# A change to a kernel

A Trainium2 kernel in Tile. Each change is traced through the code before it is run; then its result is given, and at the end why.

## The inputs

From the reference program:

~~~python
D_MODEL = 1024
BATCH = 1
SEQ = 1024
DEPTH = 2
DEC_BATCH = 8
DEC_SEQ = 1
PAST_LEN = 8192
PAGE_SIZE = 128
N_MIXERS = 2
N_RET_LAYERS = (DEPTH + 1) // 2
N_MLP_LAYERS = DEPTH // 2
RET_HEADS = 4
RET_DK = D_MODEL // RET_HEADS
RET_DV = 2 * RET_DK
RET_QKW = RET_HEADS * RET_DK
RET_VW = RET_HEADS * RET_DV
RET_CHUNK = 128
ROPE_BASE = 10000.0
MLP_WIDTH = 2 * D_MODEL
MLP_GROUPS = 8
MLP_GW = MLP_WIDTH // MLP_GROUPS
MLP_CHUNK = 128
ALPHA = (2 * DEPTH) ** 0.25
BETA = (8 * DEPTH) ** -0.25
LN_EPS = 1e-5
kernel_name = 'retnet_gmlp_interleaved_step'
_first_inputs = setup_inputs
_narrow_inputs = setup_inputs
~~~

The reference program's inputs, by name, type and shape:

~~~text
x_prompt: float32 [1, 1024, 1024]
x_sample: float32 [8, 1, 1024]
state_ret: float32 [1, 8, 4, 256, 512]
ln_gain: float32 [2, 1024]
ln_bias: float32 [2, 1024]
w_in_ret: float32 [1, 1024, 6144]
gn_gain_ret: float32 [1, 2048]
w_out_ret: float32 [1, 2048, 1024]
w_in_mlp: float32 [1, 1024, 6144]
ln_gain_mlp: float32 [1, 2048]
ln_bias_mlp: float32 [1, 2048]
w_spatial: float32 [1, 8, 128, 128]
b_spatial: float32 [1, 8, 128]
w_out_mlp: float32 [1, 2048, 1024]
~~~

## The kernel

This version passes the check below. Parts that the changes do not touch are left out, as marked.

~~~python
import math
from contextlib import ExitStack
import numpy as np
import concourse.bass as bass
import concourse.tile as tile
from concourse import mybir
from concourse._compat import with_exitstack
from concourse.masks import make_identity
F32 = mybir.dt.float32
F32R = mybir.dt.float32r
AF = mybir.ActivationFunctionType
ALU = mybir.AluOpType
PSUM = bass.MemoryType.PSUM
DRAM = bass.MemoryType.DRAM
D = 1024
SEQ = 1024
NB = 8
T = SEQ + NB
H = 4
DV = 512
KT = 8
TB = SEQ // 128
CH = 256
NCH = SEQ // CH
GR = 8
MW = 2048
PAST = 8192
# ... lines 28 to 34 stand in the diff
    nc = tc.nc
# ... lines 36 to 42 stand in the diff
    dram = ctx.enter_context(tc.tile_pool(name="dram", bufs=1, space=DRAM))
    def S(name, shape=(128, T), dt=F32):
        return big.tile(list(shape), dt, tag="s", name=name)
    def PS(name):
# ... lines 47 to 58 stand in the diff
    for _ in range(8):
        pe.transpose(warm[:, :128], ident, ident)
    mhalf = const.tile([128, 8], F32, name="mhalf")
    pool.memset(mhalf, -0.5)
    gneg = const.tile([128, 2 * H], F32, name="gneg")
    epsg = const.tile([128, 2 * H], F32, name="epsg")
    gng = const.tile([128, 16], F32, name="gng")
    bsp = const.tile([128, GR], F32, name="bsp")
    w00 = const.tile([NB, GR], F32, name="w00")
    b00 = const.tile([NB, GR], F32, name="b00")
    xd = const.tile([128, KT, 16], F32R, name="xd")
# ... lines 70 to 77 left out
    mdT = const.tile([128, 16, NB], F32, name="mdT")
    vst = const.tile([128, TB, GR, 6], F32, name="vst")
    vmv = const.tile([128, TB, 2], F32, name="vmv")
    vrs = const.tile([128, TB], F32, name="vrs")
# ... lines 82 to 87 left out
    gv_s = [dram.tile([128, TB, 256], F32, name=f"gv_s{g}") for g in range(GR)]
    y_s = [dram.tile([128, 4, SEQ], F32, name=f"y_s{q}") for q in range(4)]
    raw, W = {}, {}
    NP = a["w"].shape[0]
    def wload(p):
        if p >= NP:
            return
        for half in range(2):
            wload_half(p, half)
# ... lines 97 to 100 left out
    def wsplit(p, part, eng=dve):
        if p >= NP:
            return
        half, lo = divmod(part, 2)
        src = raw[p][half]
        if lo == 0:
            t = S(f"wh{p}_{half}", (128, 1024), F32R)
            act.copy(t, src)
            W.setdefault(p, []).append([t])
        else:
            t = S(f"wl{p}_{half}", (128, 1024), F32R)
# ... lines 112 to 118 stand in the diff
        for fn in todo:
            fn()
    def stream_step(p, g):
        run_later()
        if p in PAIRS:
            if g in (0, 2):
                wload(p + 2 + g // 2)
# ... lines 126 to 143 left out
        if 1 <= g <= 4 and p + 1 not in HOLD_SPLIT:
            wsplit(p + 1, g - 1)
    def wk(p, kt, n_kt_half, cols):
        half, k = divmod(kt, n_kt_half)
        hh, ll = W[p][half]
        return hh[:, k * cols:(k + 1) * cols], ll[:, k * cols:(k + 1) * cols]
    def fm_piece(p, xh, xl, evac, kt_outer=False, per_group=None):
        def one(ps, kt, blk, c):
# ... lines 152 to 158 stand in the diff
                per_group(kt)
                for c in range(3):
                    for b in range(2):
                        one(pss[c, b], kt, b, c)
            for c in range(3):
                evac(c, pss[c, 0], pss[c, 1])
            return
        for c in range(3):
# ... lines 167 to 175 left out
            evac(c, pss[0], pss[1])
    def tm_piece(p, xh, xl, xdec, evac, evac_dec, hook=None):
        n = 512 if p in PAIRS else 256
        def wt(kt):
            return wk(p + kt // 4, kt % 4, 2, 512) if p in PAIRS else wk(p, kt, 4, 256)
        for i in range(TB):
            stream_step(p, i)
            ps = PS(f"tm{p}_{i}")
# ... lines 184 to 190 stand in the diff
        ps = PS(f"tmd{p}")
        for kt in range(KT):
            wh, wl = wt(kt)
            mm(ps[:16, :n], xdec[:, kt, :], wh, kt == 0, False)
            mm(ps[:16, :n], xdec[:, kt, :], wl, False, kt == KT - 1)
        evac_dec(ps)
    def dec_fold(ps, n, name, then):
        t16 = small.tile([16, 512], F32, tag="t16", bufs=1, name=f"t16{name}")
# ... lines 199 to 202 left out
        def add():
            dve.tensor_tensor(r8[:, :n], t16[:8, :n], t8[:, :n], ALU.add)
            then(r8)
        later.append(add)
    def rstd_of(var, eps, np_, n, name):
        t = small.tile([128, 8], F32, tag="rs_t", name=f"rst{name}")
        r = small.tile([128, 8], F32, tag="rs_r", name=f"rsr{name}")
        if isinstance(eps, float):
            dve.tensor_scalar(t[:np_, :n], var, eps, None, ALU.add)
        else:
# ... lines 213 to 220 stand in the diff
    w0 = S("wr0_0", (128, 1024))
    w0h, w0l = S("wh0_0", (128, 1024), F32R), S("wl0_0", (128, 1024), F32R)
    raw[0], W[0] = [w0], [[w0h, w0l]]
    def xload(kt, k=1):
        xr[kt] = S(f"xr{kt}")
        for cs in cuts(T, k):
            sp.dma_start(xr[kt][:, cs], a["xT"][kt][:, cs])
    def w0load(kt):
        cs = slice(kt * 256, (kt + 1) * 256)
        sp.dma_start(w0[:, cs], a["w"][0, 0][:, cs])
    def w0split(kt):
        cs = slice(kt * 256, (kt + 1) * 256)
# ... lines 233 to 242 left out
    for kt in range(3, KT):
        xload(kt)
    cos, sin = S("cos"), S("sin")
    def xsplit(kt):
        if kt < 4:
# ... lines 248 to 255 stand in the diff
        if kt == 3:
            wload(1)
            sp.dma_start(cos, a["cos"])
            sp.dma_start(sin, a["sin"])
            sp.dma_start(gneg, a["gneg"])
            sp.dma_start(epsg, a["epsg"])
            sp.dma_start(gng, a["gng"])
            sp.dma_start(bsp, a["bsp"])
# ... lines 264 to 269 left out
    def rotary(p, h, is_k):
        st = {}
        def evac(c, p1, p2):
# ... lines 273 to 276 left out
            sl = slice(c * CW, (c + 1) * CW)
# ... lines 278 to 285 left out
            def dec():
                for b, t in enumerate((o1, o2)):
                    sp.dma_start(qk_s[h][:, 2 * is_k + b, :], t[:, :SEQ])
                    td = t[:, SEQ:T]
                    if is_k:
                        pool.tensor_scalar(kd_dec[:, h, b, :], td, 1.0 / 16.0, None, ALU.mult)
                    else:
                        pool.tensor_copy(qd_dec[:, h, b, :], td)
# ... lines 294 to 296 left out
        st = {}
        def evac(i, ps):
            if i % 2 == 0:
                st["t"] = S(f"v{p}_{i}", (128, 2, DV))
            t = st["t"]
            act.activation(t[:, i % 2, :], ps, AF.Copy, scale=gneg[:, 2 * h + i % 2:2 * h + i % 2 + 1])
            if i % 2 == 1:
                sp.dma_start(v_s[h][:, i - 1:i + 1, :], t)
        def dec(ps):
            dec_fold(ps, DV, f"v{p}", lambda r: sp.dma_start(vd_s[h], r))
        return evac, dec
    def g_evac(p, h, part):
        st = {}
        def evac(c, p1, p2):
            if c == 0:
                st["t"] = (S(f"g{p}_0"), S(f"g{p}_1"))
            sl = slice(c * CW, (c + 1) * CW)
            for b, ps in enumerate((p1, p2)):
                t = st["t"][b]
                act.activation(t[:, sl], ps[:, :CW], AF.Silu)
                if c == 2:
                    sp.dma_start(g_s[h][:, 2 * part + b, :], t[:, :SEQ])
                    act.copy(gd[:, 4 * h + 2 * part + b, :], t[:, SEQ:T])
# ... lines 320 to 354 left out
        hl = U[n]["hl"] = S(f"dhl{n}", (128, 2, DV), F32R)
# ... lines 356 to 361 left out
        hl = U.pop(n)["hl"]
# ... lines 363 to 375 left out
    def dec_norm(h):
        st = small.tile([128, 2, 6], F32, tag="st", bufs=4, name=f"dst{h}")
        mv = small.tile([128, 2, 2], F32, tag="mv", bufs=3, name=f"dmv{h}")
        ps = dec_ps.pop(h)[:NB, :]
        dve.bn_stats(st[:NB, 0, :], ps)
        dve.bn_aggr(mv[:NB, 0, :], st[:NB, 0, :])
        rs = rstd_of(mv[:NB, 0, 1:2], EPS, NB, 1, f"d{h}")
# ... lines 383 to 387 left out
    def dec_y(h, r):
        ps = PS(f"dyt{h}")
        for e in range(4):
            pe.transpose(ps[:, e * NB:(e + 1) * NB], r[:, e * 128:(e + 1) * 128], ident[:NB, :NB])
        for e in range(4):
            eb = 4 * h + e
            dve.tensor_scalar(ydT[:, eb, :], ps[:, e * NB:(e + 1) * NB], gng[:, eb:eb + 1], None, ALU.mult)
    def dec_gate():
# ... lines 396 to 402 stand in the diff
        if n >= NS:
            return
        h, c = divmod(n, NCH)
        r = R[n]
        r["qk"] = S(f"qk{n}", (128, 4, CH))
        r["v"] = S(f"vv{n}", (128, 2, DV))
        r["g"] = S(f"gg{n}", (128, 4, CH))
# ... lines 410 to 412 left out
    def r_split(n):
# ... lines 414 to 416 left out
        for k in ("qk", "v"):
            hh = S(f"{k}h{n}", (128, 1024), F32R)
            ll = S(f"{k}l{n}", (128, 1024), F32R)
            src = r[k].rearrange("p a b -> p (a b)")
# ... lines 421 to 428 left out
        ps = PS(f"kt{n}")
# ... lines 430 to 441 left out
        hh, ll = r["qkh"], r["qkl"]
# ... lines 443 to 498 left out
        sh, sl = r["s"]
# ... lines 500 to 503 left out
    def r_stat(n):
# ... lines 505 to 508 left out
        st = small.tile([128, 2, 6], F32, tag="st", bufs=4, name=f"st{n}")
# ... lines 510 to 515 left out
    def r_on(n):
# ... lines 517 to 519 left out
        rs = r["rs"]
# ... lines 521 to 523 left out
        for ib in range(2):
            act.activation(on[:, ib, :], r["o"][ib], AF.Identity, bias=nb[:, ib:ib + 1], scale=rs[:, ib:ib + 1])
        r["on"] = on
    def r_y(n):
        if n < 0:
            return
# ... lines 530 to 535 stand in the diff
                for ib in range(2):
                    pe.transpose(ps[:, e * CH + ib * 128:e * CH + (ib + 1) * 128],
# ... lines 538 to 544 stand in the diff
        def __init__(self, p0, ysrc, yload, ydec, xres, xdres, layer):
            self.p0, self.ysrc, self.yload, self.ydec = p0, ysrc, yload, ydec
            self.xres, self.xdres, self.layer = xres, xdres, layer
            self.st = {}
            self.pre, self.yhl, self.dps, self.L = {}, {}, [], {}
        def ysplit(self, q, t2):
            if q > 3:
                return
            src = self.ysrc(q, t2)
            hh = S(f"yh{self.p0}_{q}_{t2}", (128, 4, 256), F32R)
            ll = S(f"yl{self.p0}_{q}_{t2}", (128, 4, 256), F32R)
            act.copy(hh, src)
            (pool if t2 % 2 else dve).tensor_tensor(ll, src, f(hh), ALU.subtract)
            self.yhl[q, t2] = (hh, ll)
        def pre_load(self, tb):
            if tb < TB:
                t = self.pre[tb] = S(f"pre{self.p0}_{tb}", (128, D))
                sp.dma_start(t, self.xres[tb * 128:(tb + 1) * 128, :])
            elif tb == TB:
                t = self.pre[tb] = S(f"pred{self.p0}", (NB, D))
                sp.dma_start(t, self.xdres)
        def group(self, q, n, tb):
            pp = self.p0 + 2 * q + n
            ps = PS(f"op{pp}_{tb}")
            hh, ll = self.yhl[q, tb // 2]
            sl = slice((tb % 2) * 128, (tb % 2) * 128 + 128)
            for k in range(4):
                wh, wl = wk(pp, k, 2, 512)
                mm3(ps, hh[:, k, sl], ll[:, k, sl], wh, wl, k == 0, k == 3)
            dst = self.pre[tb][:, n * 512:(n + 1) * 512]
# ... lines 575 to 594 left out
                self.st[tb] = small.tile([128, 2, 6], F32, tag="st", bufs=4, name=f"lst{self.p0}_{tb}")
# ... lines 596 to 602 left out
        def ln_apply(self, tb, fin, cuts=1):
# ... lines 604 to 617 left out
        def run(self, fin, extra, last, early=None):
# ... lines 619 to 652 left out
            for tb in range(TB):
# ... lines 654 to 664 left out
                elif tb == TB - 1:
                    add = self.ln_apply(tb - 1, fin)
# ... lines 667 to 672 left out
                if tb == 2:
                    for i in range(2):
                        self.ln_half(TB, i)
                    self.ln_stats(TB)
                if tb == 3:
                    self.ln_apply(TB, fin)(pool)
    x1 = {"pend": []}
    x1d = const.tile([128, KT, 16], F32R, name="x1d")
# ... lines 681 to 710 stand in the diff
        if tb == 7:
            x1_transpose()
        if tb == 0:
            wload(32)
        if tb == 5:
            wload(33)
# ... lines 717 to 723 stand in the diff
            if p >= 5:
                if p == 5 and g == 0:
                    dec_load(0)
                if p in PAIRS:
                    if g % 2:
                        dec_step(2 * (p - 5) + g // 2)
                elif g in (1, 4):
# ... lines 731 to 739 left out
                    r_split(1)
        return hook
    p = 0
    for h in range(H):
# ... lines 744 to 751 stand in the diff
        ev, dec = v_evac(p, h)
        tm_piece(p, xh, xl, xd, ev, dec, hook=dhook(p))
        p += 2
    for h in range(H):
# ... lines 756 to 762 stand in the diff
        pool.affine_select(out=ms, in_=ms, pattern=[[1, ms.shape[-1]]], compare_op=ALU.is_ge, fill=0.0, base=0,
                           channel_multiplier=-1)
    r_pre(0)
    r_load(2)
    for n in range(NS):
        run_later()
# ... lines 769 to 786 left out
        if n == NS - 1:
            for t2 in range(4):
                outb.ysplit(0, t2)
            outb.pre_load(0)
            outb.pre_load(1)
    r_stat(NS - 1)
    r_on(NS - 1)
    def r_last(q, n, tb):
        if q == 0 and n == 0 and tb == 3:
# ... lines 796 to 829 stand in the diff
        dmv = small.tile([128, 2, 2], F32, tag="dmv4", bufs=1, name="vdmv")
        for i in range(4):
            dve.bn_stats(dst[:NB, i, :], vd[i // 2][:, (i % 2) * 512:(i % 2 + 1) * 512])
        dve.bn_aggr(dmv[:NB, 0, :], dst[:NB, :, :])
        VD["m"] = dmv
        drs = rstd_of(dmv[:NB, 0, 1:2], EPS, NB, 1, "vd")
        VD["r"] = small.tile([128, 8], F32, tag="drs4", bufs=1, name="vdrs")
        dve.tensor_copy(VD["r"][:NB, 0:1], drs[:NB, 0:1])
    def vd_load(i):
        gb = S(f"vdg{i}", (NB, 1024))
        bb = S(f"vdb{i}", (NB, 1024))
        sl = slice(i * 1024, (i + 1) * 1024)
        sp.dma_start(gb, a["mlng"][0, sl].partition_broadcast(NB))
        sp.dma_start(bb, a["mlnb"][0, sl].partition_broadcast(NB))
        VD[i] = (gb, bb)
    def vd_norm(i):
        gb, bb = VD[i]
        sl = slice(i * 1024, (i + 1) * 1024)
        t = vd[i]
        dve.scalar_tensor_tensor(t, t, VD["m"][:NB, 0, 0:1], gb, ALU.subtract, ALU.mult)
        dve.scalar_tensor_tensor(t, t, VD["r"][:NB, 0:1], bb, ALU.mult, ALU.add)
        sp.dma_start(o["mv"][:, sl], t)
        m = VD["d", i] = S(f"md{i}", (NB, 1024))
        for g in range(4):
            cs = slice(g * 256, (g + 1) * 256)
            gg = 4 * i + g
            dve.tensor_scalar(m[:, cs], t[:, cs], w00[:, gg:gg + 1], b00[:, gg:gg + 1], ALU.mult, ALU.add)
    def vd_tr(i):
        m = VD["d", i]
        ps = PS(f"md{i}")
        for k in range(8):
            pe.transpose(ps[:, k * NB:(k + 1) * NB], m[:, k * 128:(k + 1) * 128], ident[:NB, :NB])
        act.copy(mdT[:, 8 * i:8 * i + 8, :], ps[:, :8 * NB].rearrange("p (k t) -> p k t", k=8))
    y1d = const.tile([128, 16, 16], F32R, name="y1d")
    G = [dict() for _ in range(GR + 2)]
    def s_load(g):
        if g >= GR:
            return
        G[g]["v"] = []
        for half in range(2):
            t = S(f"lv{g}_{half}", (128, 4, 256))
            sp.dma_start(t, gv_s[g][:, half * 4:half * 4 + 4, :])
            G[g]["v"].append(t)
        gbw = S(f"gbw{g}", (128, 640))
        gt, bt, wr = gbw[:, 0:256], gbw[:, 256:512], gbw[:, 512:640]
        sp.dma_start(gt, a["mlng"][0, g * 256:(g + 1) * 256].partition_broadcast(128))
        sp.dma_start(bt, a["mlnb"][0, g * 256:(g + 1) * 256].partition_broadcast(128))
        sp.dma_start(wr, a["wsT"][g])
        G[g].update(gt=gt, bt=bt, wr=wr)
    def s_prep(g, part):
# ... lines 880 to 882 left out
        if part == 0:
# ... lines 884 to 887 left out
            wl = small.tile([128, 128], F32R, tag="wsl", name=f"wsl{g}")
# ... lines 889 to 892 left out
        half, sub = divmod(part, 2)
# ... lines 894 to 898 left out
        if sub == 1:
            hh = S(f"vh{g}_{half}", (128, 4, 256), F32R)
            ll = S(f"vl{g}_{half}", (128, 4, 256), F32R)
# ... lines 902 to 904 left out
    def s_mix(g):
        q = G[g]
        wh, wl = q["w"]
        q["m"] = []
        for half in range(2):
            hh, ll = q["vhl"][half]
            t = S(f"mx{g}_{half}", (128, 4, 256))
            for c in range(2):
                ps = PS(f"mx{g}_{half}_{c}")
                mm3(ps, wh, wl, hh[:, 2 * c:2 * c + 2, :], ll[:, 2 * c:2 * c + 2, :], True, True)
                act.activation(t[:, 2 * c:2 * c + 2, :], ps.rearrange("p (a b) -> p a b", a=2), AF.Identity,
                               bias=bsp[:, g:g + 1])
            q["m"].append(t)
# ... lines 918 to 945 stand in the diff
            return
# ... lines 947 to 1000 stand in the diff
    def fin_c(tb, t, cs):
        sp.dma_start(o["ys"] if tb == TB else o["yp"][tb * 128:(tb + 1) * 128, cs], t[:, cs] if tb < TB else t)
    outc.run(fin_c, lambda tb: None, True, last_y)
def _arrays(inp):
    c = np.ascontiguousarray
    x = np.asarray(inp["x_prompt"]).reshape(SEQ, D)
    xs = np.asarray(inp["x_sample"]).reshape(NB, D)
    xt = np.concatenate([x, xs], axis=0).T.reshape(KT, 128, T)
    def w_in(w):
        n = w.shape[1] // 256
        return w.reshape(2, 4, 128, n, 256).transpose(3, 0, 2, 1, 4).reshape(n, 2, 128, 1024)
    def w_out(w):
        return w.reshape(4, 2, 2, 128, 2, 512).transpose(0, 4, 1, 3, 2, 5).reshape(8, 2, 128, 1024)
# ... lines 1014 to 1019 stand in the diff
    order = []
    for h in range(H):
# ... lines 1022 to 1032 stand in the diff
    inv = np.power(10000.0, (-np.arange(half, dtype=np.float32) / np.float32(half)).astype(np.float64)).astype(np.float32)
    pos = np.concatenate([np.arange(SEQ), np.full(NB, PAST)]).astype(np.float32)
    ang = (pos[None, :] * inv[:, None]).astype(np.float32).astype(np.float64)
    j = np.arange(128, dtype=np.float64)
    gneg = np.zeros((128, 2 * H), np.float32)
    epsg = np.zeros((128, 2 * H), np.float32)
# ... lines 1039 to 1042 left out
    ws = np.asarray(inp["w_spatial"])[0]
    bs = np.asarray(inp["b_spatial"])[0]
    return {
# ... lines 1046 to 1049 left out
        "mlng": c(np.asarray(inp["ln_gain_mlp"])), "mlnb": c(np.asarray(inp["ln_bias_mlp"])),
        "ws": c(ws), "wsT": c(ws.transpose(0, 2, 1)), "bsr": c(bs), "bsp": c(bs.T),
        "cos": np.cos(ang).astype(np.float32), "sin": np.sin(ang).astype(np.float32),
        "gneg": gneg, "epsg": epsg,
    }
_OUT = {"yp": (SEQ, D), "ys": (NB, D), "rp": (H, 256, DV), "rs": (NB, H, 256, DV), "mv": (NB, MW)}
def kernel(**inputs):
# ... lines 1057 to 1063 stand in the diff
        retnet_gmlp_step(tc, a, o)
    r = run_bass_kernel_spmd(nc, [{"in_" + k: v for k, v in arrays.items()}], core_ids=[0]).results[0]
    return (r["out_yp"].reshape(1, SEQ, D), r["out_ys"].reshape(NB, 1, D), r["out_rp"].reshape(1, 1, H, 256, DV),
            r["out_rs"].reshape(1, NB, H, 256, DV), r["out_mv"].reshape(1, NB, 1, MW))
~~~

## The check

Each version is built for the chip and then run in the instruction-level simulator with its race detector on. The run must end, and the outputs must be finite and agree with the reference within bounds. A version can fail by a data race, a semaphore race, a deadlock, NaN or inf, wrong values, a read of memory that it has not written, or a refusal by the build. The simulator fills memory that was never written with NaN and refuses most reads of bytes that still belong to an earlier tile. Tile gives a tile its slot at its first write; tiles of one tag take their slots in the order in which the code first writes them, while other ready work may be reordered; a deadlock over slots is found when the kernel is built. The race detector takes semaphore waits and drains, with what follows from them, as order. Queue order serves between TensorE's matmuls and transposes, except in the row-tile case below; on another engine it does not order a compute instruction's write after an earlier compute instruction's read, whatever the distance. It also counts as data races, when nothing orders them, two engines on one PSUM bank and 32-partition quadrant, reads included; two matmuls from different row tiles of one tiling mode into one bank and quadrant; and two Pool instructions in which different Q7 cores both read or both write the same 16 partitions, the cores being counted from each operand's start partition. A wait on an engine's compute instruction covers its earlier compute instructions. Most reads of SBUF or PSUM bytes last written under another tensor's name are refused, padding included.

## Change 1, to the kernel above

~~~diff
--- before.py
+++ after.py
@@ -28,7 +28,8 @@
 ALPHA = 4.0 ** 0.25
 EPS = 1e-5
 CW = 344
-NSLOT = 31
+HT = T // 2
+NSLOT = 48
 GAMMA = [1.0 - 2.0 ** (-5.0 - h) for h in range(H)]
 @with_exitstack
 def retnet_gmlp_step(ctx: ExitStack, tc: tile.TileContext, a, o):
@@ -36,7 +37,6 @@
     act, dve, pool, pe, sp = nc.scalar, nc.vector, nc.gpsimd, nc.tensor, nc.sync
     ctx.enter_context(tc.manual_schedule())
     const = ctx.enter_context(tc.tile_pool(name="const", bufs=1))
-    xp = ctx.enter_context(tc.tile_pool(name="xp", bufs=2))
     big = ctx.enter_context(tc.tile_pool(name="big", bufs=NSLOT))
     small = ctx.enter_context(tc.tile_pool(name="small", bufs=2))
     psp = ctx.enter_context(tc.tile_pool(name="psp", bufs=8, space=PSUM))
@@ -47,12 +47,12 @@
         return psp.tile([128, 512], F32, tag="ps", name=name)
     def f(ap):
         return ap.bitcast(F32)
-    def mm(out, lhs, rhs, start, stop):
-        pe.matmul(out, lhs, rhs, start=start, stop=stop)
-    def mm3(out, lh, ll, rh, rl, start, stop):
-        mm(out, lh, rh, start, False)
-        mm(out, lh, rl, False, False)
-        mm(out, ll, rh, False, stop)
+    def mm(out, lhs, rhs, start, stop, skip=False):
+        pe.matmul(out, lhs, rhs, start=start, stop=stop, skip_group_check=skip)
+    def mm3(out, lh, ll, rh, rl, start, stop, skip=False):
+        mm(out, lh, rh, start, False, skip)
+        mm(out, lh, rl, False, False, skip)
+        mm(out, ll, rh, False, stop, skip)
     ident = const.tile([128, 128], F32, name="ident")
     make_identity(nc, ident)
     warm = psp.tile([128, 512], F32, tag="ps", name="warm")
@@ -112,7 +112,7 @@
             eng.tensor_tensor(t, src, f(W[p][half][0]), ALU.subtract)
             W[p][half].append(t)
     HOLD_LOAD, HOLD_SPLIT = (24, 25, 31, 32, 33, 63), (24, 31, 32, 63)
-    PAIRS = (2, 6, 10, 14, 34, 36, 38)
+    PAIRS = (2, 6, 10, 14)
     later = []
     def run_later():
         todo, later[:] = later[:], []
@@ -152,7 +152,7 @@
             wh, wl = wk(p, kt, 4, 256)
             wh, wl = wh[:, blk * 128:blk * 128 + 128], wl[:, blk * 128:blk * 128 + 128]
             sl = slice(c * CW, (c + 1) * CW)
-            mm3(ps[:, :CW], wh, wl, xh[:, kt, sl], xl[:, kt, sl], kt == 0, kt == KT - 1)
+            mm3(ps[:, :CW], wh, wl, xh[kt][:, sl], xl[kt][:, sl], kt == 0, kt == KT - 1)
         if kt_outer:
             pss = {(c, b): PS(f"fm{p}_{c}_{b}") for c in range(3) for b in range(2)}
             for kt in range(KT):
@@ -184,7 +184,7 @@
             sl = slice(i * 128, (i + 1) * 128)
             for kt in range(KT):
                 wh, wl = wt(kt)
-                mm3(ps[:, :n], xh[:, kt, sl], xl[:, kt, sl], wh, wl, kt == 0, kt == KT - 1)
+                mm3(ps[:, :n], xh[kt][:, sl], xl[kt][:, sl], wh, wl, kt == 0, kt == KT - 1)
             evac(i, ps)
             if hook:
                 hook(i)
@@ -213,8 +213,8 @@
             dve.tensor_tensor(t[:np_, :n], var, eps, ALU.add)
         pool.tensor_tensor(r[:np_, :n], t[:np_, :n], mhalf[:np_, :n], ALU.pow)
         return r
-    xh = xp.tile([128, KT, T], F32R, tag="x", name="xh")
-    xl = xp.tile([128, KT, T], F32R, tag="x", name="xl")
+    xh = [S(f"xh{kt}", (128, T), F32R) for kt in range(KT)]
+    xl = [S(f"xl{kt}", (128, T), F32R) for kt in range(KT)]
     xr = {}
     def cuts(n, k):
         return [slice(i * (n // k), (i + 1) * (n // k)) for i in range(k)]
@@ -248,8 +248,8 @@
             w0split(kt)
         eng = dve if kt % 2 == 0 or kt == 1 else pool
         for cs in cuts(T, 3 if kt == 0 else 1):
-            act.copy(xh[:, kt, cs], xr[kt][:, cs])
-            eng.tensor_tensor(xl[:, kt, cs], xr[kt][:, cs], f(xh[:, kt, cs]), ALU.subtract)
+            act.copy(xh[kt][:, cs], xr[kt][:, cs])
+            eng.tensor_tensor(xl[kt][:, cs], xr[kt][:, cs], f(xh[kt][:, cs]), ALU.subtract)
         if kt == 2:
             for part in (2, 3):
                 wsplit(0, part)
@@ -396,7 +396,7 @@
         dve.tensor_tensor(ydT, ydT, gd, ALU.mult)
         dve.tensor_copy(yd[:, :, 0:8], ydT)
         dve.tensor_tensor(yd[:, :, 8:16], ydT, f(yd[:, :, 0:8]), ALU.subtract)
-    yT, RC = [], {}
+    yT, RC = {}, {}
     NS = H * NCH
     R = [dict() for _ in range(NS + 3)]
     def r_load(n):
@@ -530,6 +530,7 @@
         h, c = divmod(n, NCH)
         r = R[n]
         on = r["on"]
+        yT[h, c] = S(f"yT{h}_{c}", (128, 4, CH))
         for ep in range(2):
             ps = PS(f"y{n}_{ep}")
             for e in range(2):
@@ -538,7 +539,7 @@
                                  on[:, ib, (2 * ep + e) * 128:(2 * ep + e + 1) * 128], ident)
             for e in range(2):
                 eb = 4 * h + 2 * ep + e
-                dve.scalar_tensor_tensor(yT[eb // 8][:, eb % 8, c * CH:(c + 1) * CH], ps[:, e * CH:(e + 1) * CH],
+                dve.scalar_tensor_tensor(yT[eb // 4, c][:, eb % 4, :], ps[:, e * CH:(e + 1) * CH],
                                          gng[:, eb:eb + 1], r["g"][:, 2 * ep + e, :], ALU.mult, ALU.mult)
         r.clear()
     class OutProj:
@@ -681,30 +682,66 @@
     def fin_b(tb, t, cs):
         sp.dma_start(x1_s[tb] if tb < TB else x1d_s, t)
         x1["pend"].append((tb, t))
+    X, XR = {}, {}
+    def x_cells(d, key, name, dt):
+        d[key] = [S(f"{name}_{kp}", (128, 2, HT), dt) for kp in range(2)]
+        return d[key]
+    def x_op(key, kt, sl):
+        hh, ll = X[key]
+        return hh[kt // 2][:, kt % 2, sl], ll[kt // 2][:, kt % 2, sl]
+    def x1_half(i):
+        for j in range(2):
+            x_cells(XR, (i, j), f"x1r{i}{j}", F32)
+            X[f"a{i}{j}"] = [[S(f"x1{n}{i}{j}_{kp}", (128, 2, HT), F32R) for kp in range(2)] for n in "hl"]
     def x1_transpose():
         tb, t = x1["pend"].pop(0)
-        if "h" not in x1:
-            x1["h"] = xp.tile([128, KT, T], F32R, tag="x", name="x1h")
-            x1["l"] = xp.tile([128, KT, T], F32R, tag="x", name="x1l")
+        if tb in (0, 4):
+            x1_half(tb // 4)
         if tb == TB:
             ps = PS("xtd")
             for k in range(KT):
                 pe.transpose(ps[:, k * NB:(k + 1) * NB], t[:, k * 128:(k + 1) * 128], ident[:NB, :NB])
             pk = ps[:, :KT * NB].rearrange("p (k t) -> p k t", k=KT)
-            act.copy(x1["h"][:, :, SEQ:T], pk)
-            dve.tensor_tensor(x1["l"][:, :, SEQ:T], pk, f(x1["h"][:, :, SEQ:T]), ALU.subtract)
-            dve.tensor_copy(x1d[:, :, 0:8], f(x1["h"][:, :, SEQ:T]))
-            dve.tensor_copy(x1d[:, :, 8:16], f(x1["l"][:, :, SEQ:T]))
-            return
-        for half in range(2):
-            ps = PS(f"xt{tb}_{half}")
+            xdr = x1["d"] = small.tile([128, KT, NB], F32, tag="xdr", bufs=1, name="xdr")
+            act.copy(xdr, pk)
+            act.copy(x1d[:, :, 0:8], pk)
+            dve.tensor_tensor(x1d[:, :, 8:16], pk, f(x1d[:, :, 0:8]), ALU.subtract)
+            return
+        i, col = tb // 4, (tb % 4) * 128
+        sl = slice(col, col + 128)
+        for j in range(2):
+            ps = PS(f"xt{tb}_{j}")
             for k in range(4):
-                pe.transpose(ps[:, k * 128:(k + 1) * 128], t[:, (half * 4 + k) * 128:(half * 4 + k + 1) * 128], ident)
-            sl = slice(tb * 128, (tb + 1) * 128)
-            k4 = slice(half * 4, half * 4 + 4)
-            p4 = ps.rearrange("p (k t) -> p k t", k=4)
-            act.copy(x1["h"][:, k4, sl], p4)
-            dve.tensor_tensor(x1["l"][:, k4, sl], p4, f(x1["h"][:, k4, sl]), ALU.subtract)
+                pe.transpose(ps[:, k * 128:(k + 1) * 128], t[:, (j * 4 + k) * 128:(j * 4 + k + 1) * 128], ident)
+            hh, ll = X[f"a{i}{j}"]
+            for kp in range(2):
+                p2 = ps[:, kp * 256:kp * 256 + 256].rearrange("p (k t) -> p k t", k=2)
+                act.copy(hh[kp][:, :, sl], p2)
+                dve.tensor_tensor(ll[kp][:, :, sl], p2, f(hh[kp][:, :, sl]), ALU.subtract)
+                act.copy(XR[i, j][kp][:, :, sl], p2)
+    def x1_dec(i):
+        sl, ds = slice(HT - 4, HT), slice(4 * i, 4 * i + 4)
+        for j in range(2):
+            for kp in range(2):
+                k2 = slice(4 * j + 2 * kp, 4 * j + 2 * kp + 2)
+                pool.tensor_copy(XR[i, j][kp][:, :, sl], x1["d"][:, k2, ds])
+                if (i, j) != (1, 0):
+                    hh, ll = X[f"a{i}{j}"]
+                    pool.tensor_copy(hh[kp][:, :, sl], f(x1d[:, k2, ds]))
+                    pool.tensor_copy(ll[kp][:, :, sl], f(x1d[:, k2, 8 + 4 * i:12 + 4 * i]))
+    def x1_sum(key, part):
+        kp, sub = divmod(part, 2)
+        dst, in0, in1, op = {"s1": ((1, 0), (1, 0), (1, 1), ALU.add), "s2": ((1, 0), (1, 0), (0, 0), ALU.subtract),
+                             "s3": ((0, 0), (1, 1), (1, 0), ALU.subtract),
+                             "s4": ((0, 1), (0, 1), (1, 0), ALU.subtract)}[key]
+        if part == 0:
+            X[key] = [[S(f"x{key}{n}_{k}", (128, 2, HT), F32R) for k in range(2)] for n in "hl"]
+        r = XR[dst][kp]
+        if sub == 0:
+            dve.tensor_tensor(r, XR[in0][kp], XR[in1][kp], op)
+            act.copy(X[key][0][kp], r)
+        else:
+            dve.tensor_tensor(X[key][1][kp], r, f(X[key][0][kp]), ALU.subtract)
     def extra_b(tb):
         if tb >= 3:
             x1_transpose()
@@ -717,7 +754,7 @@
         if 2 <= tb <= 5:
             wsplit(32, tb - 2, eng=pool)
     def ysrc_b(q, t2):
-        return yT[q // 2][:, (q % 2) * 4:(q % 2) * 4 + 4, t2 * 256:(t2 + 1) * 256]
+        return yT.pop((q, t2))
     outb = OutProj(24, ysrc_b, lambda q, t2: None, yd, a["x"], a["xs"], 0)
     def dhook(p):
         def hook(g):
@@ -744,8 +781,9 @@
         for which in range(2):
             if p == 0:
                 fm_piece(p, xh, xl, rotary(p, h, which), kt_outer=True, per_group=xsplit)
-                dve.tensor_copy(xd[:, :, 0:8], f(xh[:, :, SEQ:T]))
-                dve.tensor_copy(xd[:, :, 8:16], f(xl[:, :, SEQ:T]))
+                for kt in range(KT):
+                    dve.tensor_copy(xd[:, kt, 0:8], f(xh[kt][:, SEQ:T]))
+                    dve.tensor_copy(xd[:, kt, 8:16], f(xl[kt][:, SEQ:T]))
             else:
                 fm_piece(p, xh, xl, rotary(p, h, which), per_group=dhook(p))
             p += 1
@@ -756,7 +794,6 @@
         for part in range(2):
             fm_piece(p, xh, xl, g_evac(p, h, part), per_group=dhook(p))
             p += 1
-    yT.extend(xp.tile([128, KT, T], F32, tag="x", name=f"yT{i}") for i in range(2))
     mask = RC["mask"] = S("mask", (128, 384))
     pool.memset(mask, 1.0)
     for ms in (mask[:, :CH], mask[:, CH:]):
@@ -796,34 +833,244 @@
             r_y(NS - 1)
     outb.run(fin_b, extra_b, False, r_last)
     vd = [S(f"vd{i}", (NB, 1024)) for i in range(2)]
-    def gv_evac(g, ng):
-        st = {}
-        n = 4 // ng
-        def evac(i, ps):
-            if i % n == 0:
-                st["t"] = S(f"gv{g}_{i}", (128, n, ng, 256))
-            t = st["t"]
-            act.activation(t[:, i % n], ps[:, :ng * 256].rearrange("p (a b) -> p a b", a=ng), AF.Gelu)
-            for k in range(ng):
-                dve.bn_stats(vst[:, i, g + k, :], t[:, i % n, k, :])
-            if i % n == n - 1:
-                for k in range(ng):
-                    sp.dma_start(gv_s[g + k][:, i - n + 1:i + 1, :], t[:, :, k, :])
+    def gv_dec(g, w):
         def dec(ps):
-            w = ng * 256
             dec_fold(ps, w, f"gv{g}", lambda r: act.activation(
                 vd[g // 4][:, (g % 4) * 256:(g % 4) * 256 + w], r[:, :w], AF.Gelu))
-        return evac, dec
-    def hook_x1(i):
-        if i in (1, 2, 4):
+        return dec
+    def gv_evac(g):
+        st = {}
+        def evac(i, ps):
+            if i % 4 == 0:
+                st["t"] = S(f"gv{g}_{i}", (128, 4, 256))
+            t = st["t"]
+            act.activation(t[:, i % 4], ps[:, :256], AF.Gelu)
+            dve.bn_stats(vst[:, i, g, :], t[:, i % 4, :])
+            if i % 4 == 3:
+                sp.dma_start(gv_s[g][:, i - 3:i + 1, :], t)
+        return evac
+    def tm_plain(p, g, hook):
+        evac = gv_evac(g)
+        for i in range(TB):
+            hook(i)
+            ps = PS(f"tm{p}_{i}")
+            for kt in range(KT):
+                xs = x_op(f"a{i // 4}{kt // 4}", kt % 4, slice((i % 4) * 128, (i % 4) * 128 + 128))
+                mm3(ps[:, :256], *xs, *wk(p, kt, 4, 256), kt == 0, kt == KT - 1)
+            evac(i, ps)
+            run_later()
+        ps = PS(f"tmd{p}")
+        for kt in range(KT):
+            for n, w in enumerate(wk(p, kt, 4, 256)):
+                mm(ps[:16, :256], x1d[:, kt, :], w, kt == 0 and n == 0, kt == KT - 1 and n == 1)
+        gv_dec(g, 256)(ps)
+    PRODUCTS = ("p5", "p1", "p3", "p6", "p2", "p7", "p4")
+    XKEY = {"p5": "s1", "p1": "a00", "p3": "s4", "p6": "s2", "p2": "a01", "p7": "s3", "p4": "a11"}
+    OUT = {"p5": (1, 1), "p1": (0, 0), "p3": (0, 1), "p6": (0, 1), "p2": (0, 0), "p7": (1, 1), "p4": (1, 0)}
+    BANK = {"p5": "c", "p3": "c", "p2": "b", "p1": "a", "p6": "a", "p7": "a", "p4": "a"}
+    def products(units):
+        seq = []
+        for n, u in enumerate(units):
+            own = [(u, k) for k in PRODUCTS]
+            if n:
+                seq.insert(len(seq) - 1, own.pop(0))
+            seq += own
+        return seq
+    class Unit:
+        FIRST = ("p5", "p1", "p2")
+        def __init__(self, p, n):
+            self.p, self.n, self.ps, self.op, self.q = p, n, {}, {}, {}
+        def low(self, k, src):
+            h, l = self.op[k]
+            dve.tensor_tensor(l, src, f(h), ALU.subtract)
+    class TmUnit(Unit):
+        STEPS, PARTS = 4, ((0,), (1,), (2,), ())
+        def load(self):
+            self.b = {}
+            for j, n in ((0, 1), (0, 0), (1, 1), (1, 0)):
+                t = self.b[j, n] = S(f"wr{self.p}_{j}{n}", (128, 1024))
+                sp.dma_start(t, a["w"][self.p + n, j])
+        def prep(self, k, part):
+            b = self.b
+            if part == 0:
+                if k == "p5":
+                    b["t1"] = S(f"wt{self.p}_1", (128, 1024))
+                    dve.tensor_tensor(b["t1"], b[0, 1], b[0, 0], ALU.subtract)
+                if k == "p3":
+                    b["t3"] = S(f"wt{self.p}_3", (128, 1024))
+                    dve.tensor_tensor(b["t3"], b[1, 1], b[0, 1], ALU.subtract)
+                if k == "p6":
+                    dve.tensor_tensor(b[0, 1], b[1, 1], b["t1"], ALU.subtract)
+                if k == "p4":
+                    dve.tensor_tensor(b[1, 0], b[1, 0], b[0, 1], ALU.subtract)
+            src = b[{"p5": "t1", "p1": (0, 0), "p3": (1, 1), "p6": (0, 1), "p2": (1, 0), "p7": "t3", "p4": (1, 0)}[k]]
+            if part == 1:
+                self.op[k] = [S(f"w{n}{self.p}_{k}", (128, 1024), F32R) for n in "hl"]
+                act.copy(self.op[k][0], src)
+            if part == 2:
+                self.low(k, src)
+        def step(self, k, i):
+            ch, first = BANK[k], k in self.FIRST
+            if first and i % 2 == 0:
+                self.ps[ch, i // 2] = PS(f"tm{self.p}{ch}_{i // 2}")
+            ps = self.ps[ch, i // 2]
+            wh, wl = self.op[k]
+            sl = slice(i * 128, i * 128 + 128)
+            out = ps[:, (i % 2) * 256:(i % 2) * 256 + 256]
+            for kt in range(4):
+                ws = slice(kt * 256, kt * 256 + 256)
+                mm3(out, *x_op(XKEY[k], kt, sl), wh[:, ws], wl[:, ws], first and kt == 0 and i % 2 == 0, kt == 3,
+                    skip=not first or i % 2 == 1)
+            if i % 2:
+                self.evac(k, i // 2, ps)
+            if i == 3:
+                self.dec(k)
+        def cell(self, i, n):
+            if (i, n) not in self.q:
+                self.q[i, n] = S(f"gv{self.n}_{i}{n}", (128, 4, 256))
+            return self.q[i, n]
+        def evac(self, k, h, ps):
+            i, n = OUT[k]
+            t = self.cell(i, n)[:, 2 * h:2 * h + 2, :]
+            p2 = ps.rearrange("p (a b) -> p a b", a=2)
+            if k in ("p5", "p1", "p3"):
+                act.copy(t, p2)
+                return
+            if k == "p4":
+                act.activation(t, p2, AF.Gelu)
+            else:
+                dve.tensor_tensor(t, t, p2, ALU.add)
+            if h == 1:
+                later.append(lambda: self.out(i, n, k != "p4"))
+        def out(self, i, n, gelu):
+            t = self.cell(i, n)
+            if gelu:
+                act.activation(t, t, AF.Gelu)
+            def stats():
+                for b in range(4):
+                    dve.bn_stats(vst[:, 4 * i + b, self.n + n, :], t[:, b, :])
+                sp.dma_start(gv_s[self.n + n][:, 4 * i:4 * i + 4, :], t)
+            later.append(stats)
+        def dec(self, k):
+            where = {"p5": ((0, 1),), "p1": ((0, 0), (0, 1)), "p3": ((1, 1),), "p2": ((1, 0),)}.get(k, ())
+            if k == "p5":
+                self.dps = PS(f"tmd{self.p}")
+            for j, n in where:
+                out = self.dps[:16, n * 256:n * 256 + 256]
+                start = k == "p5"
+                for kt in range(4):
+                    ws = slice(kt * 256, kt * 256 + 256)
+                    for m, w in enumerate(self.op[k]):
+                        mm(out, x1d[:, 4 * j + kt, :], w[:, ws], start and kt == 0 and m == 0,
+                           kt == 3 and m == 1, skip=not start)
+            if k == "p2":
+                gv_dec(self.n, 512)(self.dps)
+    class FmUnit(Unit):
+        STEPS, PARTS = 2, ((0, 1), (2, 3))
+        BY_DMA = ("p5", "p6", "p7", "p4")
+        def load(self):
+            self.b = {}
+            for j in range(2):
+                t = S(f"wr{self.p}_{j}", (128, 2, 512))
+                sp.dma_start(t, a["w"][self.p, j])
+                for n in range(2):
+                    self.b[j, n] = t[:, n, :]
+        def prep(self, k, part):
+            b = self.b
+            if part == 0:
+                if k == "p5":
+                    t = S(f"wt{self.p}_1", (128, 2, 512))
+                    b["t1"], b["t3"] = t[:, 0, :], t[:, 1, :]
+                    dve.tensor_tensor(b["t1"], b[0, 1], b[0, 0], ALU.subtract)
+                    dve.tensor_tensor(b["t3"], b[1, 1], b[0, 1], ALU.subtract)
+                if k == "p6":
+                    dve.tensor_tensor(b[0, 1], b[1, 1], b["t1"], ALU.subtract)
+                if k == "p4":
+                    dve.tensor_tensor(b[1, 0], b[1, 0], b[0, 1], ALU.subtract)
+            src = b[{"p5": "t1", "p1": (0, 0), "p3": (1, 1), "p6": (0, 1), "p2": (1, 0), "p7": "t3", "p4": (1, 0)}[k]]
+            if part == 1:
+                t = S(f"w{self.p}_{k}", (128, 2, 512), F32R)
+                self.op[k] = t[:, 0, :], t[:, 1, :]
+                act.copy(t[:, 0, :], src)
+            if part == 2:
+                if k in self.BY_DMA:
+                    act.mul(self.op[k][1], src, -1.0)
+                else:
+                    self.low(k, src)
+            if part == 3 and k in self.BY_DMA:
+                pool.dma_start(self.op[k][1], src, accum_op=ALU.add)
+        def step(self, k, c):
+            ch, first = BANK[k], k in self.FIRST
+            if first:
+                self.ps[ch, c] = PS(f"fm{self.p}{ch}_{c}")
+            ps = self.ps[ch, c][:, :258]
+            wh, wl = self.op[k]
+            sl = slice(c * 258, c * 258 + 258)
+            for kt in range(4):
+                ws = slice(kt * 128, kt * 128 + 128)
+                mm3(ps, wh[:, ws], wl[:, ws], *x_op(XKEY[k], kt, sl), first and kt == 0, kt == 3, skip=not first)
+            i, n = OUT[k]
+            if k == "p5":
+                if c == 0:
+                    self.q = [S(f"{s}{self.n}") for s in "us"]
+            t = self.q[n][:, i * HT + c * 258:i * HT + c * 258 + 258]
+            if k in ("p5", "p1", "p3"):
+                act.copy(t, ps)
+            elif k == "p4":
+                act.activation(t, ps, AF.Gelu)
+            else:
+                dve.tensor_tensor(t, t, ps, ALU.add)
+            if c == 1:
+                u, s = self.q
+                if k == "p7" and self.n % 2:
+                    later.append(lambda: act.activation(s, s, AF.Silu))
+                if k == "p4":
+                    def out():
+                        act.activation(u[:, :HT], u[:, :HT], AF.Gelu)
+                        if self.n % 2 == 0:
+                            act.activation(s, s, AF.Silu)
+                        later.append(lambda: dve.tensor_tensor(u, u, s, ALU.mult))
+                    later.append(out)
+    def hook_x1(s):
+        if s in (1, 2, 4):
             x1_transpose()
-    for g, ng in ((0, 1), (1, 1), (2, 2), (4, 2), (6, 2)):
-        ev, dec = gv_evac(g, ng)
-        tm_piece(32 + g, x1["h"], x1["l"], x1d, ev, dec, hook=hook_x1 if g == 0 else None)
-    for tb in range(TB):
-        dve.bn_aggr(vmv[:, tb, :], vst[:, tb, :, :])
-    rs = rstd_of(vmv[:, :, 1], EPS, 128, 8, "v")
-    dve.tensor_copy(vrs, rs)
+        if s == 5:
+            x1_dec(0)
+            x1_dec(1)
+        if 6 <= s < 14:
+            e = s - 6
+            for part in (2 * (e % 2), 2 * (e % 2) + 1):
+                x1_sum(("s1", "s2", "s3", "s4")[e // 2], part)
+        if 1 <= s <= 4:
+            wsplit(33, s - 1)
+    tms = [TmUnit(34 + 2 * m, 2 + 2 * m) for m in range(3)]
+    fms = [FmUnit(40 + fb, fb) for fb in range(2 * GR)]
+    LEAD, LOAD = 8, 16
+    seq = products(tms + fms)
+    first, at, n = {}, {}, 16
+    for u, k in seq:
+        first[u, k] = n
+        n += u.STEPS
+    for (u, k), n in first.items():
+        if k == "p5":
+            at.setdefault(n - LOAD, []).append(u.load)
+        for m, parts in enumerate(u.PARTS):
+            for part in parts:
+                at.setdefault(n - LEAD + m, []).append(lambda u=u, k=k, part=part: u.prep(k, part))
+    def before(s):
+        run_later()
+        for fn in at.pop(s, ()):
+            fn()
+    def hook_plain(s):
+        before(s)
+        hook_x1(s)
+    for g in range(2):
+        tm_plain(32 + g, g, lambda i, g=g: hook_plain(8 * g + i))
+    def v_stats():
+        for tb in range(TB):
+            dve.bn_aggr(vmv[:, tb, :], vst[:, tb, :, :])
+        rs = rstd_of(vmv[:, :, 1], EPS, 128, 8, "v")
+        later.append(lambda: later.append(lambda: dve.tensor_copy(vrs, rs)))
     VD = {}
     def vd_stats():
         dst = small.tile([128, 4, 6], F32, tag="dst4", bufs=1, name="vdst")
@@ -918,28 +1165,21 @@
     def s_y(g, blk):
         q = G[g]
         fb = 2 * g + blk
-        ug = q["u"][blk]
+        ug = fms[fb].q[0]
         for half in range(2):
             ps = PS(f"yt{g}_{blk}_{half}")
             for k in range(4):
                 pe.transpose(ps[:, k * 128:(k + 1) * 128], q["m"][half][:, k, blk * 128:(blk + 1) * 128], ident)
             if half == 0:
-                q["yt"] = S(f"yy{g}_{blk}", (128, 1024))
-            y = q["yt"]
-            dve.tensor_tensor(y[:, half * 512:(half + 1) * 512], ps, ug[:, half * 512:(half + 1) * 512], ALU.mult)
-        sp.dma_start(y_s[fb // 4][:, fb % 4, :], q["yt"])
+                y = q["yt"] = S(f"yy{g}_{blk}", (128, 1024))
+            dve.tensor_tensor(y[:, half * 512:(half + 1) * 512], ps, ug[:, half * HT:half * HT + 512], ALU.mult)
+        sp.dma_start(y_s[fb // 4][:, fb % 4, :], y)
         t = small.tile([128, NB], F32, tag="ydt", name=f"ydt{fb}")
-        dve.tensor_tensor(t, mdT[:, fb, :], ug[:, SEQ:T], ALU.mult)
+        ugd = ug.rearrange("p (i t) -> p i t", i=2)[:, :, 512:HT]
+        dve.tensor_tensor(t.rearrange("p (i t) -> p i t", i=2), mdT[:, fb, :].rearrange("p (i t) -> p i t", i=2), ugd,
+                          ALU.mult)
         dve.tensor_copy(y1d[:, fb, 0:8], t)
         dve.tensor_tensor(y1d[:, fb, 8:16], t, f(y1d[:, fb, 0:8]), ALU.subtract)
-    def ug_evac(g, func, key):
-        def evac(c, p1, p2):
-            if c == 0:
-                G[g][key] = (S(f"{key}{g}_0"), S(f"{key}{g}_1"))
-            sl = slice(c * CW, (c + 1) * CW)
-            for b, ps in enumerate((p1, p2)):
-                act.activation(G[g][key][b][:, sl], ps[:, :CW], func)
-        return evac
     YC = {}
     def yload_c(q, t2):
         if q > 3:
@@ -947,54 +1187,73 @@
         t = YC[q, t2] = S(f"ly{q}_{t2}", (128, 4, 256))
         sp.dma_start(t, y_s[q][:, :, t2 * 256:(t2 + 1) * 256])
     outc = OutProj(56, lambda q, t2: YC.pop((q, t2)), yload_c, y1d, x1_s.rearrange("t p d -> (t p) d"), x1d_s, 1)
-    s_load(0)
-    for g in range(GR):
-        def hook_u(i, g=g):
-            if g == 0:
-                if 2 <= i <= 5:
-                    s_prep(0, i - 2)
-                if i == 5:
-                    s_load(1)
-            else:
-                if i == 0:
+    def hook_c2(fb, o):
+        g, odd = divmod(fb, 2)
+        if fb == 0:
+            if o == 0:
+                s_load(0)
+            if o == 2:
+                vd_load(0)
+            if o == 4:
+                vd_stats()
+                vd_load(1)
+            if o == 6:
+                v_stats()
+            if o in (7, 9):
+                vd_norm((o - 7) // 2)
+            if o == 11:
+                vd_tr(0)
+            if o == 13:
+                vd_tr(1)
+        if g == 0:
+            if fb == 0 and o in (8, 10, 12):
+                s_prep(0, (o - 8) // 2)
+            if (fb, o) == (1, 0):
+                s_prep(0, 3)
+            if (fb, o) == (1, 2):
+                s_mix(0)
+                s_load(1)
+            if odd and o in (6, 8, 10, 12):
+                s_prep(1, (o - 6) // 2)
+        else:
+            if not odd:
+                if o == 2:
+                    s_mix(g)
+                if o == 3:
                     s_load(g + 1)
-                if g == 1 and i == 1:
-                    vd_tr(0)
-                    vd_tr(1)
-                if i == 3:
-                    s_y(g - 1, 0)
-                if i == 5:
-                    s_y(g - 1, 1)
-                    G[g - 1].clear()
-        def hook_g(i, g=g):
-            if i == 0:
-                s_mix(g)
-            if g == 0:
-                if i == 0:
-                    vd_load(0)
-                    vd_load(1)
-                if i == 1:
-                    vd_stats()
-                if i in (3, 4):
-                    vd_norm(i - 3)
-            if g < GR - 1:
-                if i >= 2:
-                    s_prep(g + 1, i - 2)
-            else:
-                if i in (0, 2):
-                    yload_c(0, i)
-                    yload_c(0, i + 1)
-                if i in (1, 3):
-                    outc.ysplit(0, i - 1)
-                    outc.ysplit(0, i)
-                if i == 4:
-                    outc.pre_load(0)
-                    outc.pre_load(1)
-        fm_piece(40 + 2 * g, x1["h"], x1["l"], ug_evac(g, AF.Gelu, "u"), per_group=hook_u)
-        fm_piece(41 + 2 * g, x1["h"], x1["l"], ug_evac(g, AF.Silu, "s"), per_group=hook_g)
-        for b in range(2):
-            u, s_ = G[g]["u"][b], G[g]["s"][b]
-            pool.tensor_tensor(u, u, s_, ALU.mult)
+                if o in (8, 11):
+                    s_prep(g + 1, (o - 8) // 3)
+            elif o in (2, 5):
+                s_prep(g + 1, 2 + (o - 2) // 3)
+        if o == 7 and fb:
+            s_y((fb - 1) // 2, (fb - 1) % 2)
+        if fb == 2 * GR - 1:
+            if o == 4:
+                wload(56)
+            if o in (6, 7, 8, 9):
+                wsplit(56, o - 6)
+                yload_c(0, o - 6)
+            if o == 10:
+                wload(57)
+            if 10 <= o < 14:
+                outc.ysplit(0, o - 10)
+            if o == 13:
+                outc.pre_load(0)
+                outc.pre_load(1)
+    period = {}
+    for fb in range(2 * GR):
+        end = first[fms[fb + 1], "p5"] if fb + 1 < 2 * GR else first[fms[fb], "p5"] + 18
+        for s in range(first[fms[fb], "p5"], end):
+            period[s] = fb, s - first[fms[fb], "p5"]
+    for u, k in seq:
+        for i in range(u.STEPS):
+            s = first[u, k] + i
+            before(s)
+            if s in period:
+                hook_c2(*period[s])
+            u.step(k, i)
+    for _ in range(4):
+        run_later()
     def last_y(q, n, tb):
         if q == 0 and n == 0 and tb in (2, 4):
             s_y(GR - 1, tb // 2 - 1)
@@ -1014,6 +1273,9 @@
     def w_pair(w):
         n = w.shape[1] // 512
         return w.reshape(2, 2, 2, 128, n, 512).transpose(4, 0, 1, 3, 2, 5).reshape(2 * n, 2, 128, 1024)
+    def w_both(u, g):
+        w = np.stack([u.reshape(2, 4, 128, 16, 128), g.reshape(2, 4, 128, 16, 128)])
+        return w.transpose(4, 1, 3, 0, 2, 5).reshape(16, 2, 128, 1024)
     a0 = w_in(np.asarray(inp["w_in_ret"])[0])
     q, k, g = a0[0:4], a0[4:8], a0[16:24]
     v = w_pair(np.asarray(inp["w_in_ret"])[0][:, 2 * D:2 * D + MW])
@@ -1022,11 +1284,10 @@
         order += [q[h], k[h], v[2 * h], v[2 * h + 1]]
     order += list(g)
     a1 = w_in(np.asarray(inp["w_in_mlp"])[0])
-    u, v, g = a1[0:8], a1[8:16], a1[16:24]
+    v = a1[8:16]
     order += list(w_out(np.asarray(inp["w_out_ret"])[0]))
-    order += list(v[:2]) + list(w_pair(np.asarray(inp["w_in_mlp"])[0][:, MW + 512:2 * MW]))
-    for i in range(8):
-        order += [u[i], g[i]]
+    order += list(v)
+    order += list(w_both(np.asarray(inp["w_in_mlp"])[0][:, :MW], np.asarray(inp["w_in_mlp"])[0][:, 2 * MW:]))
     order += list(w_out(np.asarray(inp["w_out_mlp"])[0]))
     w = np.stack(order)
     half = 128
@@ -1057,7 +1318,7 @@
     import concourse.bacc as bacc
     from concourse.bass_utils import run_bass_kernel_spmd
     arrays = _arrays(inputs)
-    nc = bacc.Bacc("TRN2", target_bir_lowering=False, num_devices=1)
+    nc = bacc.Bacc("TRN2", target_bir_lowering=False, num_devices=1, dynamic_dma_scratch_size=4096)
     a = {k: nc.dram_tensor("in_" + k, v.shape, F32, kind="ExternalInput").ap() for k, v in arrays.items()}
     o = {k: nc.dram_tensor("out_" + k, s, F32, kind="ExternalOutput").ap() for k, s in _OUT.items()}
     with tile.TileContext(nc) as tc:
~~~

### Trace

1. The diff in order.
   - `NSLOT` goes from 31 to 48, `HT = 516`, and pool `xp` is removed.
   - `mm`/`mm3` gain `skip`. `PAIRS` loses 34, 36 and 38.
   - `xh`/`xl` become 16 tag-"s" tiles. `yT` becomes 16 tiles keyed (h, c).
   - x1 is stored as quarter cells `X`/`XR`, with sums s1 to s4.
   - `gv_evac` is split. `TmUnit` and `FmUnit` do seven products per 2x2 block, with banks a, b and c and a decode bank.
   - Hooks move to `before`, `later`, `at` and `period`. `s_y` reads `fms[fb].q[0]`.
   - Weight packing uses `w_both`. `dynamic_dma_scratch_size=4096`.

2. Space. The old pools took 31·4128 + 2·8·4128 = 194016 bytes per partition. The new "s" pool takes 48·4128 = 198144, plus 256 for `xdr`. Growth is 4384 bytes. The Trainium skill (SBUF) gives 16 KiB of DMA scratch taken out of 224 KiB, and the change asks for 4 KiB there, which gives back 12288. This closes.

3. Are the seven products right? s1 = a10+a11, s2 = s1-a00, s3 = a11-s2 = a00-a10, s4 = a01-s2. On the weight side t1 = b01-b00, t3 = b11-b01, T2 = b11-t1, and p4 uses b10-T2.
   - Bank c holds p5, then p5+p3. Bank a holds p1, p1+p6, +p7, +p4. Bank b holds p2.
   - (0,1) = p5+p3+p1+p6, (1,1) = p5+(p1+p6+p7), (0,0) = p1+p2, (1,0) = bank a after p4. All four blocks are right.

4. Does a second region of one bank lose its partial sum? In `TmUnit.step` the start flag is `first and kt == 0 and i % 2 == 0`. For i=0 the bank's bits are cleared. For i=1 columns 256:512 have clear bits, so the first matmul overwrites. The Trainium skill (PSUM) states this per-bank clearing. The decode bank starts once at p5 on columns 256:512, and columns 0:256 then overwrite at p1. Closed.

5. Decode sums: A0(b01-b00) + A0·b00 + A1·b11 for n=1, and A0·b00 + A1·b10 for n=0. These are correct. `gv_dec(self.n, 512)` runs at p2, the last contribution.

6. x1 columns 512:516. `x1_dec` at s=5 writes XR for all four and a00, a01 and a11. a10 is read only by `tm_plain`, at columns up to 511. The sums start at s=6. Closed.

7. Slots near s=13, counting by first write: 16 a-cells, 12 for s1 to s3, XR (1,0) and (0,1) kp1 = 2, s4 kp0 = 2, `vd0` 1, W[33] 4, wr34 4, wt 1, p5 operands 2, gv 1, p1 high 1. That is 46, and s4 kp1 adds 2, making 48. The XR pair is then released. It just fits, and no waiting cycle shows.

8. `FmUnit` low parts. `act.mul(..., -1.0)` rounds to minus the high part, and `pool.dma_start(..., accum_op=ALU.add)` adds src, giving src minus high. The DMA is on the GpSimd queue, where the Trainium skill (DMA) allows cast and accumulate. The weight load writes `t` of (128, 2, 512) from a [128, 1024] source. The element counts agree; whether the builder takes the shapes is not shown.

9. Schedule numbers. Tm unit 0 has p5 at 16, p1 at 20, p3 24, p6 28, p2 32, p7 36, unit 1 p5 at 40, and unit 0 p4 at 44. Unit 1 has p1 at 48 and p7 at 64. Unit 2 has p5 at 68, p1 at 76 and p7 at 92. Then `fms[0]` p5 takes 96 and 97, and unit 2 p4 takes 98 to 101. `period` sets o = s - 96, so unit 2 p4 runs at o = 2, 3, 4, 5.

10. Are all `vst` entries written before `v_stats` reads them? The loop body is `before(s)`, `hook_c2`, `u.step`.
   - o=5: `u.step("p4", 3)` evacuates h=1, and `later.append(lambda: self.out(...))` queues the output.
   - o=6: `before` runs `run_later`. It takes the list with `todo, later[:] = later[:], []`, then calls `out`. `out` only does `later.append(stats)`, which lands in the new list. Next `hook_c2(0, 6)` calls `v_stats()`, which immediately emits `dve.bn_aggr(vmv[:, tb, :], vst[:, tb, :, :])` for tb 0 to 7.
   - o=7: `before` runs `stats`, which emits `dve.bn_stats(vst[:, 4 * i + b, self.n + n, :], ...)`.
   
   For unit 2 p4, OUT is (1, 0) and n is 6, so `stats` writes `vst[:, 4..7, 6, :]`. `tm_plain` writes g = 0 and 1 only, and the other units write their own g. Nothing printed writes those entries earlier. The four aggregations for tb 4 to 7 are emitted ahead of their only writer.

11. Could dependency tracking mend it? It follows the order of the code. The later `bn_stats` becomes a write after the read, so the read still comes first. `vst` is a const tile with its own storage, so the bytes were never written. Lines 82 to 87 are left out, and a fill there is not shown.

12. Consequence. `rstd_of(vmv[:, :, 1], ...)` takes the result, `vrs` is copied at o=8, and `s_prep(0, 0)` at o=8 uses it for the prompt's normalisation, which reaches `yp`.

13. Other places. `s_y(fb-1)` at o=7 follows p4 at o=2 and 3, `out` at 4 and the product at 5, so it is in order. `s_y(7, 0)` is issued at fb=15 and again in `last_y` with the same values, so it is harmless. `vd_stats` at o=4 follows unit 2 p2 (88 to 91), so it is closed.

14. Weighing. The algebra, banks and slot count hold. The one certain fault is step 10: on every schedule `bn_aggr` reads `vst[:, 4:8, 6, :]` one step before its writer. The forecast is a read of memory never written; as the fill is NaN, the symptom may show as NaN in the statistics. The DMA shape in step 8 is only a possible refusal and ranks below.

Verdict before the run: it reads memory that it has not written, or goes out of bounds (chance of passing: 7 in 100).

### Result

The version read memory that it had not written, or went out of bounds.

~~~text
RuntimeError: Attempt to read data for sbuf tensor vst_103 (id: 22) accessed memory that's partially uninitialized
~~~

## Trying a fix

Step 10 found this fault: `vst_103` is `vst`, and its unwritten part matches `vst[:, 4:8, 6, :]`, whose `stats` runs at o=7 after `v_stats` at o=6. A repair that keeps `s_prep(0, 0)` at o=8 must aggregate after it and still supply `vrs` before that call, so one deferral must go too.

~~~diff
--- before.py
+++ after.py
@@ -1071,5 +1071,5 @@
             dve.bn_aggr(vmv[:, tb, :], vst[:, tb, :, :])
         rs = rstd_of(vmv[:, :, 1], EPS, 128, 8, "v")
-        later.append(lambda: later.append(lambda: dve.tensor_copy(vrs, rs)))
+        later.append(lambda: dve.tensor_copy(vrs, rs))
     VD = {}
     def vd_stats():
@@ -1198,5 +1198,5 @@
                 vd_stats()
                 vd_load(1)
-            if o == 6:
+            if o == 7:
                 v_stats()
             if o in (7, 9):
~~~

At o=7 `before` emits the last `bn_stats`, then `hook_c2` calls `v_stats`. The single deferral emits the copy to `vrs` in `before` at o=8, ahead of `s_prep(0, 0)`. No tile, slot or bank is added, and `rs` lives for a shorter stretch of code. The DVE copy waits on the Pool power, with no cycle in sight. The remaining risk is a later fault in the feed-forward units that the first run never reached. Chance of passing: 80 in 100.

The patched version passed the check.

The run confirms that the shifted call and the single deferral work together; neither hunk was tested alone, and the patched version was not run on a chip. The patch cures the fault by emitting the reader after its writer. It gives up one step of distance between the Pool power and the DVE copy to `vrs`. The need to drop a deferral rests on `s_prep` reading `vrs`, a guess at left-out lines.

## Why change 1 failed

The deciding rule comes from the code: a callback that another callback appends to `later` runs at the next `run_later`, which in the loop over `seq` is one step after the one that appended it, and Tile orders a read only after writes already emitted. Before the change, `gv_evac` emitted `bn_stats` at once, and the aggregation loop stood after every `tm_piece` call.

A chip would be harmed: the read comes before its writer in program order, so stale bytes would enter `vmv` and `vrs` for tb 4 to 7. That is not run.

The trace in hindsight. The forecast before the first run was right. Step 10 decided it, with the starts of step 9 recounted as 96 for `fms[0]` and 98 to 101 for unit 2's `p4`. Step 7's sum comes to 46 and then 48, and step 2's growth to 4384 bytes. Step 12, that `s_prep` uses `vrs` and that this reaches `yp`, rests on left-out lines; step 11 admits its own gap, which the message closes. The simulator reached `vst`, so the build accepted the slots of step 7 and the DMA shape doubted in step 8. The patched version keeps both, along with the repeated `s_y` of step 13.

To carry over. When a producer is moved behind deferred callbacks, count the steps of each nested `later.append` and compare the place where the last write is emitted, its step and its position in that step, with the place where the first read of those bytes is emitted.
